# A change to a kernel

A Trainium2 kernel in raw Bass. Each change is traced through the code before it is run; then its result is given, and at the end why.

## The inputs

From the reference program:

~~~python
D_MODEL = 1024
BATCH = 1
SEQ = 512
DEPTH = 1
D_MIX = D_MODEL
D_A = D_MIX // 2
D_B = D_MIX - D_A
HEAD_DIM = 64
N_GROUPS_A = D_A // HEAD_DIM
N_GROUPS_B = D_B // HEAD_DIM
K_SHORT = 3
K_CONFORMER = 31
K_FFN = 3
D_FF = 2816
D_IN = 3 * D_A + 2 * D_B
RMS_EPS = 1e-6
LN_EPS = 1e-5
DEPTH_2 = 2
CHUNK = 64
N_MIXERS = 2
RET_HEADS = 4
RET_DK = D_MODEL // RET_HEADS
RET_DV = 2 * RET_DK
RET_QK = RET_HEADS * RET_DK
RET_VW = RET_HEADS * RET_DV
ROPE_BASE = 10000.0
ATT_HEADS = 16
ATT_DH = D_MODEL // ATT_HEADS
PAST_CHUNKS = 8
BAND_PAST = PAST_CHUNKS * CHUNK
BAND = (PAST_CHUNKS + 1) * CHUNK
MAX_REL = 256
REL_TABLE = MAX_REL + CHUNK
D_FF_2 = 4 * D_MODEL
EPS = 1e-6
_drawn_inputs = setup_inputs
def setup_inputs(seed=0):
    out = dict(first_inputs(seed))
    for name, value in second_inputs(seed + 1).items():
        if name != "x":
            out[name + "_2"] = value
    return out
def setup_inputs(seed=0):
    import zlib
    import numpy as np
    out = dict(_drawn_inputs(seed))
    spreads = {}
    factors = {'ln_b_b': 4.739,
     'ret_gn_g_2': 13.802,
     'att_rel_bias_2': 64.0,
     'mlp_norm_g_2': 4.615,
     'att_w_in_2': 3.485,
     'att_w_out_2': 3.43}
    for name, (base, spread) in spreads.items():
        noise = np.random.default_rng([zlib.crc32(name.encode()), seed]).standard_normal(out[name].shape)
        drawn = base * np.exp(spread * noise) if base else spread * noise
        out[name] = __import__('jax').numpy.asarray(drawn.astype(out[name].dtype))
    for name, factor in factors.items():
        out[name] = (out[name] * factor).astype(out[name].dtype)
    return out
~~~

## The kernel

This version passes the check below. Parts that the changes do not touch are left out, as marked.

~~~python
from contextlib import ExitStack
import concourse.bass as bass
from concourse import mybir
import numpy as np
F32 = mybir.dt.float32
F32R = mybir.dt.float32r
ALU = mybir.AluOpType
ACT = mybir.ActivationFunctionType
P = 128
SEQ = 512
D = 1024
KT = D // P
ST = SEQ // P
# ... lines 14 to 19 left out
RET_HEADS = 4
ATT_HEADS = 16
# ... lines 22 to 26 left out
ROWS = {}
# ... lines 28 to 35 left out
BY_KEY = [0, 640, 1024, 512]
# ... lines 37 to 39 left out
SCORES = {0: (2, 0), 2: (2, 128), 3: (3, 0), 1: (2, 0)}
POOL_OUTS = (2, 5)
K4_ORDER = [0, 2, 1, 3, 4, 6, 5, 7]
NATURAL = list(range(KT))
class Count:
    def __init__(self):
        self.n, self.turn, self.per = 0, None, 0
    def value(self, off=0):
        return self.n + off if self.turn is None else self.turn * self.per + (self.n + off)
    def beyond(self, k):
        return self.turn is not None or self.n > k
class Counts:
# ... lines 52 to 54 left out
        self.block, self.unit = Count(), Count()
        self.latest = None
    def made(self, sem, k=1):
        self.of[sem].n += k
        self.latest = sem
        return k
    def next(self, sem, k=1):
        self.of[sem].n += k
        return self.of[sem].value()
    def now(self, sem):
        return self.of[sem].value()
    def own(self):
        return self.latest, self.of[self.latest].value()
    def repeat(self, turns, body):
        every = [*self.of.values(), self.block, self.unit]
        before = [x.n for x in every]
# ... lines 71 to 81 left out
def build(nc, phases, x_in, w_in, w_out, w_gate, w_up, w_down, ret_w_in, ret_w_out, att_w_in,
# ... lines 83 to 85 left out
    with ctx:
        def sb(name, shape, dt=F32):
            return ctx.enter_context(nc.sbuf_tensor(name, shape, dt))
# ... lines 89 to 95 left out
        wl = sb("w_lo", [P, 2, 2048], F32R)
# ... lines 97 to 104 left out
        work = sb("work", [P, 8448])
        r_bc = sb("r_bc", [P, SEQ])
        ssq = sb("ssq", [P, SEQ])
# ... lines 108 to 112 left out
        ps = ctx.enter_context(nc.psum_tensor("ps", [P, 8, SEQ], F32))
        bias_dram = nc.dram_tensor("bias_by_query", (ATT_HEADS, P, SEQ), F32).ap()
# ... lines 115 to 119 left out
        bn = cols[:, 48:54]
        def part(at, *shape):
            n = int(np.prod(shape))
            v = work[:, at:at + n]
# ... lines 124 to 130 stand in the diff
        bias, probs = part(0, 4, SEQ), part(2048, 2, PACKED)
        def prow(name, r):
            at, n = ROWS[name]
            assert r < n if isinstance(r, int) else True
            if isinstance(r, int):
                return prm[:, at + r:at + r + 1]
            return prm[:, bass.ds(r + at, 1)]
# ... lines 138 to 144 left out
        w_lo = sem("w_lo")
        unit_done = sem("unit_done")
        unit_taken = sem("unit_taken")
        x_added = sem("x_added")
        x_ready = sem("x_ready")
        hid_ready = sem("hid_ready")
        hi_made = sem("hi_made")
        curve_made = sem("curve_made")
        to_hi = sem("to_hi")
        to_curve = sem("to_curve")
        stats_in = sem("stats_in")
# ... lines 156 to 164 left out
        dve_step = sem("dve_step")
# ... lines 166 to 190 left out
        def _(sp):
            c = Counts(sp, sems)
            def load(matrix, k0, nk, c0, width):
                slot = c.block.n % 2
# ... lines 195 to 202 left out
            def outs_k4(matrix, k0):
                for b in range(2):
                    load(matrix, k0, 4, 512 * b, 512)
            def outs_k8(matrix, k0, nk=KT):
                for b in range(4):
                    load(matrix, k0, nk, 256 * b, 256)
            for f in phases:
# ... lines 210 to 226 left out
                if f == "ret":
                    def head(h):
                        load(ret_w_in, 0, KT, h * 256, 256)
                        load(ret_w_in, 0, KT, h * 256 + 1024, 256)
                        for c0 in (2048, 2304, 4096, 4352):
                            load(ret_w_in, 0, KT, h * 512 + c0, 256)
                        outs_k4(ret_w_out, h * 4)
                    c.repeat(RET_HEADS, head)
                if f == "att":
                    def group(g):
                        for c0 in (0, 1024, 2048):
                            load(att_w_in, 0, KT, g * 256 + c0, 256)
                    def group_pair(gp):
# ... lines 240 to 246 stand in the diff
                        for b in range(4):
                            load(w1[m], 0, KT, i * 1024 + 256 * b, 256)
                        outs_k8(w2[m], i * 8)
                    c.repeat(MLP_CHUNKS, chunk)
            assert c.block.n == n_blocks
            for n in range(KT):
# ... lines 253 to 255 left out
            sp.wait_ge(out_stored, 16 * KT)
        @block.gpsimd
        def _(pool):
            c = Counts(pool, sems)
            nc.gpsimd.memset(ones[:, :], 1.0).then_inc(ones_set, 1)
            def pair(i):
                for slot in range(2):
                    for half in range(2):
# ... lines 264 to 266 left out
                        nc.gpsimd.tensor_tensor(view[0], view[1], view[2].bitcast(F32), ALU.subtract).then_inc(w_lo, c.made(w_lo))
# ... lines 268 to 273 left out
        def _(pe):
            c = Counts(pe, sems)
            banks = [4]
            def product(o, a, b, first, last):
                nc.tensor.matmul(o, a[0], b[0], start=first, stop=False, skip_group_check=True)
                nc.tensor.matmul(o, a[0], b[1], start=False, stop=False, skip_group_check=True)
                return nc.tensor.matmul(o, a[1], b[0], start=False, stop=last, skip_group_check=True)
            def weights(slot, width):
                return [t[:, slot, :].rearrange("p (k c) -> p k c", c=width) for t in (wh, wl)]
            def unit8(rhs, nk=KT, order=None, ready=None, fresh=False, slot=None, half=None, ahead=1):
                slot = c.unit.n // 2 % 2 if slot is None else slot
                half = c.unit.n % 2 if half is None else half
                pe.wait_ge(w_lo, c.unit.value(ahead))
                others = 0 if fresh else banks[0] - 1
                if c.unit.beyond(others):
                    pe.wait_ge(unit_taken, c.unit.value(-others))
                w = weights(slot, 256)
                order = order or list(range(nk))
                for n, k in enumerate(order):
                    if ready:
                        pe.wait_ge(ready, c.next(ready))
                    a = [t[:, k, HALF * half:HALF * (half + 1)] for t in w]
# ... lines 296 to 302 stand in the diff
                w = weights(slot, 512)
                for m in range(2):
                    for k in range(4):
                        if ready and m == 0:
# ... lines 307 to 313 stand in the diff
                slot, half = c.unit.n // 2 % 2, c.unit.n % 2
                pe.wait_ge(w_lo, c.unit.value(2 - half))
                pe.wait_ge(unit_taken, c.unit.value(1 - banks[0]))
                w = weights(slot, 256)
                for m in range(2):
                    s = 2 * half + m
                    for k in range(KT):
                        a = [t[:, k, P * s:P * (s + 1)] for t in lhs]
                        mm = product(ps[:, c.unit.n % banks[0], 256 * m:256 * (m + 1)], a, [t[:, k, :] for t in w],
                                     k == 0, k == KT - 1)
                mm.then_inc(unit_done, c.made(unit_done))
                c.unit.n += 1
            def column_sums(src, col=0):
                for i in range(ST):
                    mm = nc.tensor.matmul(ps[:, 4, col + i:col + i + 1], src[:, P * i:P * (i + 1)], ones[:, 0:1],
                                          start=True, stop=True, skip_group_check=True)
                return mm
            def stats(second=None):
                pe.wait_ge(stats_in, c.next(stats_in))
                mm = column_sums(ssq)
                if second is not None:
                    mm = column_sums(second, 4)
                mm.then_inc(stats_done, c.made(stats_done))
            def spread():
                pe.wait_ge(stats_in, c.next(stats_in))
                for i in range(ST):
                    mm = nc.tensor.matmul(ps[:, 5, P * i:P * (i + 1)], ones[:, :], diag[:, i, :],
# ... lines 341 to 357 stand in the diff
                                pe.wait_ge(ready, c.next(ready))
                            a = [t[:, k, HALF * half:HALF * (half + 1)] for t in w]
                            mm = product(ps[:, (c.unit.n + n) % banks[0], :], a, [t[:, k, :] for t in rhs],
                                         k == order[0], k == order[-1])
                        if not first:
                            mm.then_inc(unit_done, c.made(unit_done))
                c.unit.n += 2
            def first_units(order, double=False):
                unit_pair(X, order=order, ready=x_ready, fresh=True)
                stats(r_bc if double else None)
                unit8(X)
                spread()
                unit8(X)
                if double:
                    spread()
            order = NATURAL
            for f in phases:
                if f == "mix":
# ... lines 376 to 389 left out
                    order = K4_ORDER
                if f == "ffn":
# ... lines 392 to 402 left out
                    order = NATURAL
                if f == "ret":
                    def head(h, first=False):
# ... lines 406 to 414 left out
                        for j in range(ST):
                            n = SEQ - P * j
                            for t in range(2):
                                mm = product(ps[:, 4 + j, 0:n], [v[:, t, P * j:P * (j + 1)] for v in (kh, kl)],
# ... lines 419 to 424 left out
                        for i in range(ST):
                            if i >= 2:
                                pe.wait_ge(o_taken, c.next(o_taken))
                            for j in range(i + 1):
                                at = BY_KEY[j] + P * (i - j)
                                mm = product(ps[:, 6 + i % 2, :], [v[:, at:at + P] for v in (pth, ptl)],
                                             [v[:, 4 + j, :] for v in (hh, hl)], j == 0, j == i)
                            mm.then_inc(mixed_done, c.made(mixed_done))
# ... lines 433 to 436 left out
                        for j in range(4):
                            for i in range(ST):
                                mm = nc.tensor.transpose(ps[:, 4 + j, P * i:P * (i + 1)],
                                                         o_sb[:, i, P * j:P * (j + 1)], ident[:, :])
                            mm.then_inc(turned, c.made(turned))
# ... lines 442 to 447 left out
                    order = K4_ORDER
                if f in ("mlp0", "mlp1"):
                    def chunk(i, first=False):
                        if first:
                            first_units(order)
                        for _ in range(4 if first else 0, 8):
                            unit8(X)
                        unit_pair(H, ready=hid_ready)
                        for _ in range(6):
                            unit8(H)
                    chunk(0, True)
                    c.repeat(MLP_CHUNKS - 1, chunk)
# ... lines 460 to 473 stand in the diff
                            if i == 1:
                                pe.wait_ge(s_taken, ST * h + 2)
                            mm = product(ps[:, bank, at:at + n], [v[rows, t, P * i:P * (i + 1)] for v in (qh, ql)],
                                         [v[rows, t, 0:n] for v in (kh, kl)], True, True)
                            if i != 0:
                                mm.then_inc(scores_done, c.made(scores_done))
                    def turn(h):
                        pe.wait_ge(p_ready, c.next(p_ready))
                        for bank, at, n in TURNED:
                            for j in range(ST):
                                if not at <= BY_KEY[j] < at + n:
                                    continue
                                for i in range(j, ST):
                                    src = BY_QUERY[i] + P * j
                                    o = BY_KEY[j] - at + P * (i - j)
                                    mm = nc.tensor.transpose(ps[:, bank, o:o + P], probs[:, h % 2, src:src + P], ident[:, :])
                            mm.then_inc(turned, c.made(turned))
                    def mix(h):
                        if h:
                            pe.wait_ge(hid_ready, c.next(hid_ready))
                        pe.wait_ge(pt_ready, c.next(pt_ready, len(TURNED)))
                        for j in range(ST):
                            t = h % 4 // 2
                            n = SEQ - P * j
# ... lines 498 to 537 stand in the diff
        def _(act):
            c = Counts(act, sems)
            act.dma_start(prm[:, :], params).then_inc(p_landed, 16)
            for i in range(X_LOADS):
                n = KT // X_LOADS
# ... lines 543 to 545 left out
            act.dma_start(ext[:, 255:575], rel_bias).then_inc(ext_landed, 16)
            def convert(n=1):
                for _ in range(n):
# ... lines 549 to 552 left out
                    slot, half = halves // 2 % 2, halves % 2
                    act.wait_ge(w_landed[slot], place.value(-(halves % 4)) * 4 + 16)
# ... lines 555 to 557 left out
            def after_unit():
                act.wait_ge(unit_done, c.next(unit_done))
                c.unit.n += 1
                convert()
            def make_root():
                act.wait_ge(to_curve, c.next(to_curve))
                nc.scalar.activation(root, ms, ACT.Sqrt).then_inc(curve_made, c.made(curve_made))
# ... lines 565 to 571 left out
            def out_units8(prepare=None):
                for d in range(KT):
                    if prepare:
                        prep(d, *prepare)
                    after_unit()
            def out_units4(prepare=None):
                for b in range(2):
                    for half in range(2):
                        for m in range(2):
                            if prepare:
                                prep(4 * b + half + 2 * m, *prepare)
                        after_unit()
            def taken():
                act.wait_ge(unit_taken, c.unit.value(1))
            def value_hi(dst, c0):
                act.wait_ge(unit_done, c.unit.value(1))
                u, half = c.unit.n, c.unit.n % 2
                for m in range(2):
                    s = 2 * half + m
                    last = nc.scalar.activation(dst[:, s, c0:c0 + 256], ps[:, u % banks[0], 256 * m:256 * (m + 1)],
# ... lines 592 to 596 left out
            banks = [4]
            convert(1)
            act.wait_ge(p_landed, 16)
            for d in range(KT):
                act.wait_ge(x_landed[d * X_LOADS // KT], 16)
                nc.scalar.activation(xh[:, d, :], x[:, d, :], ACT.Copy, scale=prow("norm_mix_g", d)).then_inc(
# ... lines 603 to 608 stand in the diff
            skewed = bass.AP(rows.tensor, rows.offset + P - 1, [rows.ap[0], [-1, P], [1, SEQ]])
            act.dma_start(bias_dram, skewed).then_inc(ext_stored, 16)
            for f in phases:
                nxt = next_prep(f)
                if f == "mix":
                    make_root()
                    for u in range(20):
                        if u in (2, 3, 6, 7):
                            t = u % 2
                            taken()
                            nc.scalar.activation(gbuf[:, t, :], gbuf[:, t, :], ACT.Sigmoid).then_inc(curve_made, c.made(curve_made))
# ... lines 620 to 627 left out
                    for t in range(4):
# ... lines 629 to 631 left out
                        act.wait_ge(*c.own())
                        nc.scalar.activation(hh[:, 4 + t, :], cacc[:, t, :], ACT.Copy).then_inc(hi_made, c.made(hi_made))
                    out_units4(nxt)
                if f == "ffn":
                    for dst, src in ((cos, cos_c), (sin, sin_c), (decay, decay_c)) if "ret" in phases else ():
                        act.dma_start(dst, src).then_inc(tab_landed, 16)
                    def chunk(i, tiles=8, prepare=None):
                        for b in range(tiles // 2):
                            for t in range(2):
                                act.wait_ge(to_curve, c.next(to_curve))
                                nc.scalar.activation(gact[:, t, :], gconv[:, t, :], ACT.Silu).then_inc(curve_made, c.made(curve_made))
# ... lines 643 to 651 left out
                if f == "ret":
                    def head(h, prepare=None):
# ... lines 654 to 657 left out
                        def v_unit(n):
                            value_hi(hh[:, 4:8, :], 256 * (n // 2))
                            act.wait_ge(unit_done, c.next(unit_done))
                            c.unit.n += 1
                            if n % 2:
                                convert(2)
# ... lines 664 to 705 left out
                if f == "att":
                    banks[0] = 2
                    make_root()
                    def qk_unit(n):
                        taken()
                        dst = (qh, kh)[n % 2]
                        nc.scalar.activation(dst[:, n // 2, :], hval[:, n % 2, :], ACT.Copy).then_inc(hi_made, c.made(hi_made))
                        act.wait_ge(unit_done, c.next(unit_done))
                        c.unit.n += 1
                        convert((1, 0, 1, 2)[n])
                    def v_unit(n):
                        value_hi(avh, 0)
                        act.wait_ge(unit_done, c.next(unit_done))
                        c.unit.n += 1
                        if n:
                            convert(2)
                    def exps(h):
                        act.wait_ge(to_curve, c.next(to_curve))
                        for i in range(ST):
                            cut = slice(BY_QUERY[i], BY_QUERY[i] + P * (i + 1))
                            last = nc.scalar.activation(probs[:, h % 2, cut], probs[:, h % 2, cut], ACT.Exp,
                                                        bias=nmx[:, i:i + 1], accum_out=rs[:, i:i + 1])
                        last.then_inc(curve_made, c.made(curve_made))
                        if h + 4 < ATT_HEADS:
                            load_bias(h + 4)
                    def probs_hi():
                        for bank, at, n in TURNED:
                            act.wait_ge(turned, c.next(turned))
                            nc.scalar.activation(pth[:, at:at + n], ps[:, bank, 0:n], ACT.Copy).then_inc(hi_made, c.made(hi_made))
                    def mixed_hi(h):
                        rows = slice(64 * (h % 2), 64 * (h % 2) + 64)
                        act.wait_ge(mixed_done, c.next(mixed_done))
                        nc.scalar.activation(hh[rows, h // 2, :], ps[rows, 7, :], ACT.Copy).then_inc(hi_made, c.made(hi_made))
# ... lines 739 to 765 stand in the diff
            c = Counts(dve, sems)
            V = nc.vector
            banks = [4]
            def bank():
                return ps[:, c.unit.n % banks[0], :]
            def refine(signal=dve_step):
                dve.wait_ge(curve_made, c.next(curve_made))
                V.reciprocal(rc, root).then_inc(dve_step, c.made(dve_step))
                dve.wait_ge(dve_step, c.now(dve_step))
                V.tensor_tensor(t4, rc, rc, ALU.mult).then_inc(dve_step, c.made(dve_step))
                dve.wait_ge(dve_step, c.now(dve_step))
                V.tensor_tensor(t4, t4, ms, ALU.mult).then_inc(dve_step, c.made(dve_step))
                dve.wait_ge(dve_step, c.now(dve_step))
                V.tensor_scalar(t4, t4, -0.5, 1.5, ALU.mult, ALU.add).then_inc(dve_step, c.made(dve_step))
                dve.wait_ge(dve_step, c.now(dve_step))
                V.tensor_tensor(rc, rc, t4, ALU.mult).then_inc(signal, c.made(signal))
                dve.wait_ge(signal, c.now(signal))
            def mean_square(n, eps):
                V.tensor_scalar(ms, ps[:, 4, 0:ST], 1.0 / n, eps, ALU.mult, ALU.add).then_inc(to_curve, c.made(to_curve))
# ... lines 785 to 789 left out
            def factor(signal=dve_step):
# ... lines 791 to 794 left out
                V.tensor_copy(r_bc[:, :], ps[:, 5, :]).then_inc(signal, c.made(signal))
                dve.wait_ge(signal, c.now(signal))
            def square(d, signal):
                dve.wait_ge(*c.own())
                V.tensor_tensor(sq[:, :], x[:, d, :], x[:, d, :], ALU.mult).then_inc(signal, c.made(signal))
                dve.wait_ge(signal, c.now(signal))
            def add_square(total, first, signal=dve_step):
                if first:
                    V.tensor_copy(total[:, :], sq[:, :]).then_inc(signal, c.made(signal))
                else:
                    V.tensor_tensor(total[:, :], total[:, :], sq[:, :], ALU.add).then_inc(signal, c.made(signal))
# ... lines 806 to 809 left out
            def finish_tile(d, before, last, prepare, unit_ends):
                kind, name, row = prepare
                first = before is None
                signal = unit_taken if unit_ends else dve_step
# ... lines 814 to 832 left out
            def out_units8(prepare=None):
                for d in range(KT):
                    dve.wait_ge(unit_done, c.next(unit_done))
                    signal = sum_signal(prepare, unit_taken)
                    V.tensor_tensor(x[:, d, :], x[:, d, :], bank(), ALU.add).then_inc(signal, c.made(signal))
                    if prepare:
                        finish_tile(d, d - 1 if d else None, d == KT - 1, prepare, True)
                    c.unit.n += 1
            def out_units4(prepare=None, between=None):
                for n, d in enumerate(K4_ORDER):
                    half, m = n // 2 % 2, n % 2
                    if m == 0:
                        dve.wait_ge(unit_done, c.next(unit_done))
                    signal = sum_signal(prepare, unit_taken if m else dve_step)
                    V.tensor_tensor(x[:, d, :], x[:, d, :], ps[:, 2 * half + m, :], ALU.add).then_inc(signal, c.made(signal))
                    if prepare:
                        finish_tile(d, K4_ORDER[n - 1] if n else None, n == KT - 1, prepare, m == 1)
                    if m:
                        c.unit.n += 1
                        if between:
                            between(n // 2)
            def scaled(dst, name=unit_taken, scale=None):
                dve.wait_ge(unit_done, c.next(unit_done))
                if scale is None:
                    i = V.tensor_tensor(dst, bank(), r_bc[:, :], ALU.mult)
                else:
                    i = V.scalar_tensor_tensor(dst, bank(), scale, r_bc[:, :], ALU.mult, ALU.mult)
                i.then_inc(name, c.made(name))
                c.unit.n += 1
            def hid_lo(k, src):
                dve.wait_ge(hi_made, c.next(hi_made))
                V.tensor_tensor(hl[:, k, :], src, hh[:, k, :].bitcast(F32), ALU.subtract).then_inc(hid_ready, c.made(hid_ready))
            dve.wait_ge(p_landed, 16)
# ... lines 866 to 874 stand in the diff
            dve.wait_ge(c_landed, 16)
            V.memset(upad[:, :, 0:PADC], 0.0).then_inc(dve_step, c.made(dve_step))
            V.memset(upad[:, :, PADC + SEQ:UPW], 0.0).then_inc(dve_step, c.made(dve_step))
            V.memset(apad[:, :, 0:1], 0.0).then_inc(dve_step, c.made(dve_step))
            V.memset(apad[:, :, SEQ + 1:SEQ + 2], 0.0).then_inc(dve_step, c.made(dve_step))
            for f in phases:
                nxt = next_prep(f)
                if f == "mix":
                    factor()
                    conv_at = [0] * 4
                    def conv(pair, taps):
                        for _ in range(taps):
# ... lines 887 to 1011 left out
                if f == "ret":
# ... lines 1013 to 1061 left out
                        def v_unit(n):
                            value_lo(hh[:, 4:8, :], hl[:, 4:8, :], 256 * (n // 2))
# ... lines 1064 to 1122 left out
                    def value_lo(hi, lo, c0):
                        dve.wait_ge(unit_done, c.next(unit_done))
                        dve.wait_ge(hi_made, c.next(hi_made))
                        half = c.unit.n % 2
                        for m in range(2):
                            s = 2 * half + m
                            signal = unit_taken if m else dve_step
                            V.scalar_tensor_tensor(lo[:, s, c0:c0 + 256], bank()[:, 256 * m:256 * (m + 1)], rc[:, s:s + 1],
                                                        hi[:, s, c0:c0 + 256].bitcast(F32), ALU.mult, ALU.subtract).then_inc(signal, c.made(signal))
                        c.unit.n += 1
# ... lines 1133 to 1136 left out
                if f in ("mlp0", "mlp1"):
                    if f == "mlp0" and "att" in phases:
                        V.memset(bias[0:64, :, 448:512], MASKED).then_inc(dve_step, c.made(dve_step))
                    def chunk(i, prepare=None):
                        for u in range(8):
                            dve.wait_ge(unit_done, c.next(unit_done))
                            h = hval[:, u % 2, :]
                            dve.wait_ge(*c.own())
                            V.scalar_tensor_tensor(h, bank(), 0.0, r_bc[:, :], ALU.max, ALU.mult).then_inc(unit_taken, c.made(unit_taken))
                            dve.wait_ge(unit_taken, c.now(unit_taken))
# ... lines 1147 to 1155 left out
                if f == "att":
                    banks[0] = 2
                    factor()
                    def value_lo():
                        dve.wait_ge(unit_done, c.next(unit_done))
                        dve.wait_ge(hi_made, c.next(hi_made))
                        half = c.unit.n % 2
                        for m in range(2):
                            s = 2 * half + m
                            signal = unit_taken if m else dve_step
                            V.scalar_tensor_tensor(avl[:, s, :], bank()[:, 256 * m:256 * (m + 1)], rc[:, s:s + 1],
                                                        avh[:, s, :].bitcast(F32), ALU.mult, ALU.subtract).then_inc(signal, c.made(signal))
                        c.unit.n += 1
                    def qk_unit(n):
                        hi, lo = ((qh, ql), (kh, kl))[n % 2]
                        scaled(hval[:, n % 2, :], scale=0.125 if n % 2 == 0 else 1.0)
# ... lines 1172 to 1186 stand in the diff
                        dve.wait_ge(curve_made, c.next(curve_made))
                        V.reciprocal(rinv, rs).then_inc(dve_step, c.made(dve_step))
                        dve.wait_ge(dve_step, c.now(dve_step))
                        for i in range(ST):
                            cut = slice(BY_QUERY[i], BY_QUERY[i] + P * (i + 1))
                            signal = p_ready if i == ST - 1 else dve_step
                            V.tensor_scalar(probs[:, h % 2, cut], probs[:, h % 2, cut], rinv[:, i:i + 1], None, ALU.mult).then_inc(signal, c.made(signal))
                    def probs_lo():
                        for bk, at, n in TURNED:
                            dve.wait_ge(hi_made, c.next(hi_made))
                            cut = slice(at, at + n)
                            V.tensor_tensor(ptl[:, cut], ps[:, bk, 0:n], pth[:, cut].bitcast(F32), ALU.subtract).then_inc(pt_ready, c.made(pt_ready))
                    def mixed_lo(h):
                        rows = slice(64 * (h % 2), 64 * (h % 2) + 64)
# ... lines 1201 to 1234 stand in the diff
                    V.tensor_tensor(x[:, n, :], x[:, n, :], r_bc[:, :], ALU.mult).then_inc(out_dve, 1)
PHASES = ["mix", "ffn", "ret", "mlp0", "att", "mlp1"]
WEIGHTS = ["w_in", "w_out", "w_gate", "w_up", "w_down", "ret_w_in_2", "ret_w_out_2", "att_w_in_2",
           "att_rel_bias_2", "att_w_out_2", "mlp_w1_2", "mlp_w2_2"]
def constants():
    half = D // RET_HEADS // 2
    f = np.float32
    inv = np.exp(-np.log(f(10000.0)) * np.arange(half, dtype=f) / f(half)).astype(f)
# ... lines 1243 to 1274 left out
~~~

## The check

Each version is built for the chip and then run in the instruction-level simulator with its race detector on. The run must end, and the outputs must be finite and agree with the reference within bounds. A version can fail by a data race, a semaphore race, a deadlock, NaN or inf, wrong values, a read of memory that it has not written, or a refusal by the build. The simulator fills memory that was never written with NaN and refuses most reads of bytes that still belong to an earlier tile.

## Change 1, to the kernel above

~~~diff
--- before.py
+++ after.py
@@ -124,7 +124,7 @@
             return v if len(shape) == 1 else v.rearrange("p (a b) -> p a b", a=shape[0])
         upad, cacc, apad, gbuf, ybuf = (part(0, 4, UPW), part(2168, 4, SEQ), part(4216, 4, SEQ + 2),
                                         part(6272, 2, SEQ), part(7296, 2, SEQ))
-        ext = work[0:ATT_HEADS, 7296:7936]
+        x_squares, ext = part(0, KT, SEQ), work[0:ATT_HEADS, 7296:7936]
         gpad, gconv, gact, hval = part(3072, 2, SEQ + 2), part(4100, 2, SEQ), part(5124, 2, SEQ), part(6148, 2, SEQ)
         cos, sin, decay = part(0, SEQ), part(512, SEQ), part(1024, RET_HEADS, SEQ)
         sg, o_sb, ptf = part(3072, 4, SEQ), part(5120, ST, SEQ), part(7168, PACKED)
@@ -240,7 +240,8 @@
                         group(gp * 2)
                         group(gp * 2 + 1)
                     c.repeat(2, group_pair)
-                    outs_k8(att_w_out, 0)
+                    outs_k4(att_w_out, 0)
+                    outs_k4(att_w_out, 4)
                 if f in ("mlp0", "mlp1"):
                     m = int(f[-1])
                     def chunk(i, m=m):
@@ -296,7 +297,7 @@
                     mm = product(ps[:, c.unit.n % banks[0], :], a, [t[:, k, :] for t in rhs], n == 0, n == nk - 1)
                 mm.then_inc(unit_done, c.made(unit_done))
                 c.unit.n += 1
-            def unit4(rhs, k0, ready=None, fresh=False):
+            def unit4(rhs, k0, ready=None, fresh=False, bank0=None):
                 slot, half = c.unit.n // 2 % 2, c.unit.n % 2
                 pe.wait_ge(w_lo, c.unit.value(1))
                 pe.wait_ge(unit_taken, c.unit.value(0 if fresh else -1))
@@ -307,7 +308,8 @@
                             pe.wait_ge(ready, c.next(ready))
                         f = half + 2 * m
                         a = [t[:, k, P * f:P * (f + 1)] for t in w]
-                        mm = product(ps[:, 2 * half + m, :], a, [t[:, k0 + k, :] for t in rhs], k == 0, k == 3)
+                        bank = (2 * half if bank0 is None else bank0) + m
+                        mm = product(ps[:, bank, :], a, [t[:, k0 + k, :] for t in rhs], k == 0, k == 3)
                 mm.then_inc(unit_done, c.made(unit_done))
                 c.unit.n += 1
             def unit_v(lhs):
@@ -341,17 +343,17 @@
                                           start=True, stop=True, skip_group_check=True)
                 mm.then_inc(stats_done, c.made(stats_done))
             X, H = (xh, xl), (hh, hl)
-            def unit_pair(rhs, nk=KT, order=None, ready=None, fresh=False, late=2):
+            def unit_pair(rhs, nk=KT, order=None, ready=None, fresh=False, late=2, across=False):
                 order = order or list(range(nk))
                 for part in (order[:-late], order[-late:]):
                     for n in range(2):
                         first = part[0] == order[0]
                         if first:
-                            pe.wait_ge(w_lo, c.unit.value(1 + n))
+                            pe.wait_ge(w_lo, c.unit.value(1 + (2 * n if across else n)))
                             others = 0 if fresh else banks[0] - 1 - n
                             if c.unit.beyond(others):
                                 pe.wait_ge(unit_taken, c.unit.value(-others))
-                        slot, half = (c.unit.n + n) // 2 % 2, n
+                        slot, half = (c.unit.n // 2 + n) % 2 if across else c.unit.n // 2 % 2, 0 if across else n
                         w = weights(slot, 256)
                         for k in part:
                             if n == 0:
@@ -460,14 +462,17 @@
                     order = NATURAL
                 if f == "att":
                     banks[0] = 2
-                    def qk_unit(n, fresh=False):
+                    def qk_unit(n):
                         slot0 = (c.unit.n - n) // 2 % 2
-                        unit8(X, slot=(slot0 + n % 2) % 2, half=n // 2, ahead=(1, 2, 0, 1)[n], fresh=fresh)
-                    def scores(h):
-                        if h % 2 == 0:
+                        unit8(X, slot=(slot0 + n % 2) % 2, half=n // 2, ahead=(1, 2, 0, 1)[n])
+                    def unit4_narrow(n):
+                        unit4(H, 0, fresh=True, bank0=0)
+                    def scores(h, tiles):
+                        if h % 2 == 0 and 0 in tiles:
                             pe.wait_ge(qk_ready, c.next(qk_ready, 2))
                         t, rows = h % 4 // 2, slice(64 * (h % 2), 64 * (h % 2) + 64)
-                        for i, (bank, at) in SCORES.items():
+                        for i in tiles:
+                            bank, at = SCORES[i]
                             n = P * (i + 1)
                             if i == 0 and h:
                                 pe.wait_ge(s_taken, ST * h)
@@ -498,40 +503,51 @@
                             mm = product(ps[:, 7, P * j:SEQ], [v[:, j, P * t:P * (t + 1)] for v in (avh, avl)],
                                          [v[:, BY_KEY[j]:BY_KEY[j] + n] for v in (pth, ptl)], j == 0, j == ST - 1)
                         mm.then_inc(mixed_done, c.made(mixed_done))
-                    unit8(X, order=order, ready=x_ready, fresh=True)
+                    banks[0] = 4
+                    unit_pair(X, order=order, ready=x_ready, fresh=True, across=True)
                     stats()
-                    qk_unit(1)
+                    qk_unit(2)
                     spread()
-                    qk_unit(2)
                     qk_unit(3)
-                    scores(0)
-                    for h in range(ATT_HEADS):
-                        s, more = h % 4, h < ATT_HEADS - 4
-                        if h + 1 < ATT_HEADS:
-                            scores(h + 1)
+                    banks[0] = 2
+                    unit_v(X)
+                    pe.wait_ge(unit_taken, c.unit.n - 1)
+                    scores(0, SCORES)
+                    unit_v(X)
+                    v_units = c.unit.n
+                    scores(1, SCORES)
+                    turn(0)
+                    for h in range(1, ATT_HEADS):
+                        s, last_group = h % 4, h >= ATT_HEADS - 4
                         if s == 0:
-                            if h:
-                                mix(h - 1)
+                            qk_unit(3)
+                            mix(h - 1)
                             unit_v(X)
+                            scores(h + 1, SCORES)
                             turn(h)
                             unit_v(X)
                             v_units = c.unit.n
                             continue
-                        if more:
-                            qk_unit((0, 0, 2, 3)[s])
+                        if last_group:
+                            unit4_narrow(s - 1)
+                        else:
+                            qk_unit(s - 1)
+                        if h + 1 < ATT_HEADS:
+                            scores(h + 1, (0, 2, 3))
                         if s == 1:
                             pe.wait_ge(unit_taken, v_units)
                         mix(h - 1)
+                        if h + 1 < ATT_HEADS:
+                            scores(h + 1, (1,))
                         turn(h)
-                        if s == 1 and more:
-                            qk_unit(1)
+                    unit4_narrow(3)
                     mix(ATT_HEADS - 1)
                     banks[0] = 4
                     pe.wait_ge(hid_ready, c.next(hid_ready, 1))
-                    unit8(H, fresh=True)
-                    for _ in range(7):
-                        unit8(H)
-                    order = NATURAL
+                    unit4(H, 4, fresh=True)
+                    for _ in range(3):
+                        unit4(H, 4)
+                    order = K4_ORDER
             stats()
             spread()
         @block.scalar
@@ -603,6 +619,8 @@
                     hi_made, c.made(hi_made))
                 if d == 1:
                     convert(1)
+            for d in range(KT):
+                nc.scalar.activation(x_squares[:, d, :], x[:, d, :], ACT.Square).then_inc(curve_made, c.made(curve_made))
             convert(2)
             act.wait_ge(ext_built, 1)
             rows = ext[:, 0:SEQ]
@@ -739,27 +757,33 @@
                     for n in range(4):
                         qk_unit(n)
                     c.of[turned].n = turned_before_att
+                    v_unit(0)
                     exps(0)
-                    for h in range(ATT_HEADS):
-                        s, more = h % 4, h < ATT_HEADS - 4
-                        if h + 1 < ATT_HEADS:
+                    v_unit(1)
+                    exps(1)
+                    probs_hi()
+                    for h in range(1, ATT_HEADS):
+                        s, last_group = h % 4, h >= ATT_HEADS - 4
+                        if s == 0:
+                            qk_unit(3)
+                            mixed_hi(h - 1)
+                            v_unit(0)
                             exps(h + 1)
-                        if s == 0:
-                            if h:
-                                mixed_hi(h - 1)
-                            v_unit(0)
                             probs_hi()
                             v_unit(1)
                             continue
-                        if more:
-                            qk_unit((0, 0, 2, 3)[s])
+                        if last_group:
+                            after_unit()
+                        else:
+                            qk_unit(s - 1)
                         mixed_hi(h - 1)
+                        if h + 1 < ATT_HEADS:
+                            exps(h + 1)
                         probs_hi()
-                        if s == 1 and more:
-                            qk_unit(1)
+                    after_unit()
                     mixed_hi(ATT_HEADS - 1)
                     banks[0] = 4
-                    out_units8(nxt)
+                    out_units4(nxt)
             make_root()
         @block.vector
         def _(dve):
@@ -866,9 +890,14 @@
             for d in range(KT):
                 dve.wait_ge(x_landed[d * X_LOADS // KT], 16)
                 input_lo(d, "norm_mix_g", 0)
-            for d in range(KT):
-                square(d, dve_step)
-                add_square(ssq, d == 0, stats_in if d == KT - 1 else dve_step)
+            dve.wait_ge(curve_made, c.next(curve_made, 2))
+            V.tensor_tensor(ssq[:, :], x_squares[:, 0, :], x_squares[:, 1, :], ALU.add).then_inc(dve_step, c.made(dve_step))
+            for d in range(2, KT):
+                dve.wait_ge(curve_made, c.next(curve_made))
+                dve.wait_ge(dve_step, c.now(dve_step))
+                signal = stats_in if d == KT - 1 else dve_step
+                V.tensor_tensor(ssq[:, :], ssq[:, :], x_squares[:, d, :], ALU.add).then_inc(signal, c.made(signal))
+            dve.wait_ge(*c.own())
             dve.wait_ge(ext_landed, 16)
             V.tensor_copy(ext[:, 0:255], ext[:, 255:256].to_broadcast([ATT_HEADS, 255])).then_inc(dve_step, c.made(dve_step))
             V.memset(ext[:, 575:640], 0.0).then_inc(ext_built, c.made(ext_built))
@@ -1172,15 +1201,18 @@
                         dve.wait_ge(hi_made, c.next(hi_made))
                         dve.wait_ge(*c.own())
                         V.tensor_tensor(lo[:, n // 2, :], hval[:, n % 2, :], hi[:, n // 2, :].bitcast(F32), ALU.subtract).then_inc(qk_ready, c.made(qk_ready))
-                    def maxima(h):
+                    def maxima(h, tiles=SCORES):
                         dve.wait_ge(bias_landed[h % 4], 32 * (h // 4 + 1))
-                        for i, (bk, at) in SCORES.items():
+                        for i in tiles:
+                            bk, at = SCORES[i]
                             n = P * (i + 1)
                             if i != 2:
                                 dve.wait_ge(scores_done, c.next(scores_done))
                             V.tensor_tensor_reduce(probs[:, h % 2, BY_QUERY[i]:BY_QUERY[i] + n], ps[:, bk, at:at + n],
                                                         bias[:, h % 4, SEQ - n:SEQ], 1.0, MASKED, ALU.add, ALU.max,
                                                         mx[:, i:i + 1]).then_inc(s_taken, c.made(s_taken))
+                        if 1 not in tiles:
+                            return
                         dve.wait_ge(*c.own())
                         V.tensor_scalar(nmx, mx, -1.0, None, ALU.mult).then_inc(to_curve, c.made(to_curve))
                     def normalise(h):
@@ -1201,34 +1233,51 @@
                         dve.wait_ge(hi_made, c.next(hi_made))
                         V.tensor_tensor(hl[rows, h // 2, :], ps[rows, 7, :], hh[rows, h // 2, :].bitcast(F32),
                                              ALU.subtract).then_inc(hid_ready, c.made(hid_ready))
+                    def out_narrow(n):
+                        dve.wait_ge(unit_done, c.next(unit_done))
+                        for m in range(2):
+                            d = K4_ORDER[2 * n + m]
+                            signal = unit_taken if m else dve_step
+                            V.tensor_tensor(x[:, d, :], x[:, d, :], ps[:, m, :], ALU.add).then_inc(signal, c.made(signal))
+                        c.unit.n += 1
+                    banks[0] = 4
                     for n in range(4):
                         qk_unit(n)
+                    banks[0] = 2
+                    value_lo()
                     maxima(0)
                     normalise(0)
-                    for h in range(ATT_HEADS):
-                        s, more = h % 4, h < ATT_HEADS - 4
-                        if h + 1 < ATT_HEADS:
+                    value_lo()
+                    maxima(1)
+                    probs_lo()
+                    normalise(1)
+                    for h in range(1, ATT_HEADS):
+                        s, last_group = h % 4, h >= ATT_HEADS - 4
+                        if s == 0:
+                            qk_unit(3)
+                            mixed_lo(h - 1)
+                            value_lo()
                             maxima(h + 1)
-                        if s == 0:
-                            if h:
-                                mixed_lo(h - 1)
-                            value_lo()
                             probs_lo()
-                            if h + 1 < ATT_HEADS:
-                                normalise(h + 1)
+                            normalise(h + 1)
                             value_lo()
                             continue
-                        if more:
-                            qk_unit((0, 0, 2, 3)[s])
+                        if last_group:
+                            out_narrow(s - 1)
+                        else:
+                            qk_unit(s - 1)
+                        if h + 1 < ATT_HEADS:
+                            maxima(h + 1, (0, 2, 3))
                         mixed_lo(h - 1)
+                        if h + 1 < ATT_HEADS:
+                            maxima(h + 1, (1,))
                         probs_lo()
                         if h + 1 < ATT_HEADS:
                             normalise(h + 1)
-                        if s == 1 and more:
-                            qk_unit(1)
+                    out_narrow(3)
                     mixed_lo(ATT_HEADS - 1)
                     banks[0] = 4
-                    out_units8(nxt)
+                    out_units4(nxt)
             factor(r_ready)
             for n in range(KT):
                 if n not in POOL_OUTS:
~~~

### Trace

**Step 1. Hunks in order.**
- Layout: `x_squares = part(0, KT, SEQ)` covers work columns 0 to 4096.
- SP: `outs_k8(att_w_out, 0)` becomes two `outs_k4`.
- PE `unit4`: gains `bank0`.
- PE `unit_pair`: gains `across`, which alters the w_lo wait, slot and half.
- PE att: units, scores, mix and turn are reordered. Four output units move into heads 13 to 15 and after, on banks 0 and 1.
- ACT: eight Square activations signal curve_made, and the att order changes.
- DVE: ssq is summed from `x_squares`, `maxima` takes tiles, `out_narrow` is new, and the order changes.

**Step 2. Squares.** Do the writes collide with upad or ext? `ext` starts at 7296 and apad at 4216, so neither overlaps columns 0 to 4096. upad and cacc do overlap. DVE waits for curve_made 2, then 3 to 8, so every ACT write has landed. `dve.wait_ge(*c.own())` then waits for the last sum before the upad memsets. ACT read x after its own x_landed waits for all d. Square is legal SBUF to SBUF on ScalarE. Each add waits on `dve_step`, and d=7 signals `stats_in` once, as before. ACT's count stands at 8 and DVE's at 8, so the first `refine` waits for 9, which `make_root` supplies. Nothing printed on PE or Pool waits on curve_made; a few Pool lines are left out.

**Step 3. Weight blocks.** Old: 4 blocks of 8x256. New: 2+2 blocks of 4x512. The count is unchanged, so `assert c.block.n == n_blocks` is unaffected. Output units number 4 narrow plus 4 wide, 8 as before. In the 512 view, f=half+2m selects flat 128-column groups of parity `half`, the same interleave as HALF in the 256 view. Converting one half therefore feeds one unit.

**Step 4. Opening of att.** Let U be the unit count at entry. Ret and mlp0 give 64 each; mix (20 plus a multiple of 4) and ffn (68, by the shapes) are also multiples of 4, so U%4=0. Even without that, DVE and PE compute the same bank. `unit_pair(across=True)` waits w_lo U+1 and U+3, using slots s0 and s0+1, half 0. Can U+3 arrive before any att unit finishes? Four halves are converted at the start and one per unit afterwards, so U+4 are available after unit U-1. No deadlock. `qk_unit(2)`: (U+2-2)//2 gives s0, half 1, wait U+2. `qk_unit(3)`: slot s0+1, half 1, wait U+4. With `banks[0] = 4` these four units use banks 0 to 3. DVE also sets 4 for its four qk units, and ACT reads hval, not a bank. Both return to 2 before the v units, while ACT stayed at 2: unit U+4 is bank 0 on all three.

**Step 5. Banks 2 and 3 pass to scores.** Units U+2 and U+3 live there. After the first `unit_v`, `c.unit.n - 1` is U+4, so `pe.wait_ge(unit_taken, ...)` covers unit U+3. DVE has then read both. The v unit itself waits for U+3, which frees bank 0. It needs w_lo U+6; ACT converts 1, 0, 1, 2 after the qk units, reaching U+6 after unit 2. That is satisfied.

**Step 6. Opening order.** PE: v, scores 0, v, scores 1, turn 0. ACT: v, exps 0, v, exps 1, probs_hi. DVE: value_lo, maxima 0, normalise 0, value_lo, maxima 1, probs_lo, normalise 1. hi_made consumers match producers: v, v, turned copies. turn(0) needs p_ready from normalise 0, which is earlier on DVE. No cycle.

**Step 7. Split scores.** For h+1=2: tiles 0, 2, 3 wait s_taken 8. Tile 1 waits 4*2+2=10, met by DVE's tiles 0 and 2 in `maxima(2, (0,2,3))`. scores_done is made for 2, 3, 1 and awaited at 0, 3, 1. `to_curve` is emitted only when tile 1 is in the call. Between the parts, DVE runs `mixed_lo(0)`, needing `mixed_hi(0)`, which on ACT precedes `exps(2)`, and PE's `mix(0)`, which precedes tile 1. The order agrees. Can maxima(2) overwrite probs[0] under turn(0)? scores(2) follows turn(0) on PE; the Trainium skill's TensorE page says matmuls complete in program order, so scores_done covers the transposes.

**Step 8. qk tiles across groups.** qk units 0, 1, 2 run at s=1, 2, 3 and unit 3 at the next s=0. At h=3, unit 2 overwrites qh[:,1]; scores(3) was finished in iteration 2. At h=4, unit 3 overwrites kh[:,1], last read by scores(3). At h=1, unit 0 overwrites tile 0, last read by scores(1). qk_ready, counted from the start of att: scores 0, 2, 4, 6 wait 2, 4, 6, 8. By h=3, six are made; scores(6) runs at h=5, after unit 3. Good.

**Step 9. s=0, h=4.** PE: qk3, mix(3), v, scores(5), turn(4), v. ACT: qk3, mixed_hi(3), v, exps(5), probs_hi, v. DVE: qk3, mixed_lo, value_lo, maxima(5), probs_lo, normalise(5), value_lo. avh is rewritten only after a v unit issued behind mix(3). mix(4) waits `v_units`. turn(4) follows mix(3), whose pt_ready wait released the turned banks.

**Step 10. Narrow units.** `unit4_narrow` at h=13 reads H tiles 0 to 3, heads 0 to 7. mix(11) already awaited hid_ready for head 10. `fresh=True` waits unit_taken for every earlier unit, so banks 0 and 1 are free; value_lo waits for ACT's read first. All four waits are met by the preceding `out_narrow` or value_lo. After the last group's v pair, w_lo reaches U+28, all four narrow units. K4_ORDER pairs (0,2), (1,3), (4,6), (5,7) match f = half + 2m in block b.

**Step 11. Final units.** After mix(15), hid_ready reaches 16: fifteen waits in mix plus one. `unit4(H, 4, fresh=True)` waits for all narrow units, then alternates banks 0/1 and 2/3. Scores(15) was read before p_ready for turn(15). Does DVE's second add to x[:,5] follow the first? unit_done follows PE's wait on narrow unit 3's unit_taken, so it does. ACT `out_units4` preps 0, 2, 1, 3 and so on, matching DVE, and `order = K4_ORDER` goes to mlp1.

**Step 12. Shared statistics columns.** nmx is rewritten by maxima(h+1) after normalise(h) awaited exps(h). rs is rewritten by exps(h+1) after to_curve, behind DVE's `c.own()` wait, which covers the reciprocal. Both close. bias slot h%4 is reloaded in exps(h), after to_curve.

**Step 13. Weighing.** No step produced a fault. The riskiest new access is scores(0) into banks 2 and 3 after the wide qk units, closed by `pe.wait_ge(unit_taken, c.unit.n - 1)`. What remains is left-out code: Pool waits and buffer aliases. The forecast is a pass.

Verdict before the run: it passes the check (chance of passing: 86 in 100).

### Result

The version passed the check.

## Why change 1 passed

A near version deadlocked:

~~~text
DeadlockException: Deadlock detected!
simulate(): machine quiescent with 54 timeline(s) still parked — deadlock:
  core 0 I-10579: parked on SemWait { wait: SyncWait { sync_type: semaphore, id: 116, ant_name: Some("to_curve"), wait_mode: sem_ge_imm, wait_value: Some(37), wait_reg: None }, receive_overhead_ns: 8 }
  core 0 I-13300: parked on SemWait { wait: SyncWait { sync_type: semaphore, id: 118, ant_name: Some("stats_done"), wait_mode: sem_ge_imm, wait_value: Some(14), wait_reg: None }, receive_overhead_ns: 7 }
[cut]
~~~

From that version to this one:

~~~diff
--- before.py
+++ after.py
@@ -344,5 +344,5 @@
                 mm.then_inc(stats_done, c.made(stats_done))
             X, H = (xh, xl), (hh, hl)
-            def unit_pair(rhs, nk=KT, order=None, ready=None, fresh=False, late=2):
+            def unit_pair(rhs, nk=KT, order=None, ready=None, fresh=False, late=2, across=False):
                 order = order or list(range(nk))
                 for part in (order[:-late], order[-late:]):
@@ -350,9 +350,9 @@
                         first = part[0] == order[0]
                         if first:
-                            pe.wait_ge(w_lo, c.unit.value(1 + n))
+                            pe.wait_ge(w_lo, c.unit.value(1 + (2 * n if across else n)))
                             others = 0 if fresh else banks[0] - 1 - n
                             if c.unit.beyond(others):
                                 pe.wait_ge(unit_taken, c.unit.value(-others))
-                        slot, half = (c.unit.n + n) // 2 % 2, n
+                        slot, half = (c.unit.n // 2 + n) % 2 if across else c.unit.n // 2 % 2, 0 if across else n
                         w = weights(slot, 256)
                         for k in part:
@@ -466,10 +466,4 @@
                         slot0 = (c.unit.n - n) // 2 % 2
                         unit8(X, slot=(slot0 + n % 2) % 2, half=n // 2, ahead=(1, 2, 0, 1)[n])
-                    def qk_pair(order):
-                        slot0 = c.unit.n // 2 % 2
-                        for k in order:
-                            pe.wait_ge(x_ready, c.next(x_ready))
-                        unit8(X, order=order, slot=slot0, half=0, ahead=1, fresh=True)
-                        unit8(X, order=order, slot=1 - slot0, half=0, ahead=3, fresh=True)
                     def unit4_narrow(n):
                         unit4(H, 0, fresh=True, bank0=0)
@@ -511,5 +505,5 @@
                         mm.then_inc(mixed_done, c.made(mixed_done))
                     banks[0] = 4
-                    qk_pair(order)
+                    unit_pair(X, order=order, ready=x_ready, fresh=True, across=True)
                     stats()
                     qk_unit(2)
@@ -1253,6 +1247,6 @@
                     value_lo()
                     maxima(0)
+                    normalise(0)
                     value_lo()
-                    normalise(0)
                     maxima(1)
                     probs_lo()
~~~

The new opening of the att phase could most easily have stalled on PE before `stats()`. DVE frees no att unit until its `factor()` is through, because `scaled` multiplies by `r_bc`. `factor()` needs the column sums that PE produces in `stats()`, after the first two units. Those two units must therefore need no release of each other.

`unit_pair` ensures this: with `fresh=True` both trips wait `unit_taken` at `c.unit.value(-others)` with `others` 0, and `c.unit.n += 2` comes only at the end. Both ask for U, the count at entry, and with `banks[0] = 4` the two units have separate banks.

The near version called `unit8(..., fresh=True)` twice. `unit8` ends with `c.unit.n += 1`, so the second call waits for `unit_taken` at U+1, the release of the first att unit. PE then never reaches `stats()`. The message fits: a wait on `stats_done` for 14 (likely DVE's) and one on `to_curve` for 37 (likely ACT's `make_root`, since `mean_square` signals `to_curve`). The PE wait itself is likely in the cut part.

The moved `normalise(0)` does not explain the stop: on ACT `exps(0)` precedes `v_unit(1)` in both versions. The deciding rule comes from the code's own counts.

On a chip. No chip run of this version is shown, and a pass in the simulator leaves that open.

The trace in hindsight. The forecast was right. Step 2 overstates one detail: "Each add waits on `dve_step`" is not true of the first add, which waits only for `curve_made` 2 and has no earlier sum to wait for. Recounts that hold: `w_lo` U+1 and U+3 in step 4; `unit_taken` U+4 and `w_lo` U+6 in step 5; `s_taken` 8 and 10 in step 7; U+28 in step 10; `hid_ready` 16 in step 11, if counted from the start of att (the semaphore already carries counts from earlier phases).

Step 4 comes nearest to the deciding place, but it closes "No deadlock" on `w_lo` alone. It omits the two `unit_taken` waits at U and the fact that DVE can release nothing before PE's `stats()`, which is where the near version stopped. Steps 5, 7 and 8 close the bank and tile reuse from printed lines. The `Counts` repeat, Pool's waits and parts of `convert` and `factor` are left out; the pass settles those doubts for the simulator only.

To carry over. When units issued before a statistics step are regrouped, compute the release count each one waits for, including when the unit counter advances, and check that the consumer can give that release before the statistics exist.
